# A change to a kernel

A Trainium2 kernel in raw Bass. Each change is traced through the code before it is run; then its result is given, and at the end why.

## The inputs

From the reference program:

~~~python
D_MODEL = 1024
BATCH = 1
SEQ = 512
DEPTH = 2
CHUNK = 64
HEAD_DIM = 64
MIX_WIDTH = D_MODEL
N_HEADS_TOTAL = MIX_WIDTH // HEAD_DIM
SWA_HEADS = N_HEADS_TOTAL // 2
SWA_KV_HEADS = SWA_HEADS // 4
FOX_HEADS = N_HEADS_TOTAL // 4
MLSTM_HEADS = N_HEADS_TOTAL - SWA_HEADS - FOX_HEADS
SWA_Q = SWA_HEADS * HEAD_DIM
SWA_KV = SWA_KV_HEADS * HEAD_DIM
FOX_W = FOX_HEADS * HEAD_DIM
MLSTM_W = MLSTM_HEADS * HEAD_DIM
IN_WIDTH = SWA_Q + 2 * SWA_KV + 3 * FOX_W + FOX_HEADS + 4 * MLSTM_W + 2 * MLSTM_HEADS
WINDOW = 128
WIN_CHUNKS = WINDOW // CHUNK
QBLK = 128
D_FF = 4 * D_MODEL
ROPE_THETA = 10000.0
EPS = 1e-6
SB_HEADS = 4
MLA_HEADS = 4
RWKV_HEADS = 8
SB_WIDTH = SB_HEADS * HEAD_DIM
MLA_WIDTH = MLA_HEADS * HEAD_DIM
RWKV_WIDTH = RWKV_HEADS * HEAD_DIM
MIX_WIDTH_2 = SB_WIDTH + MLA_WIDTH + RWKV_WIDTH
MLA_Q_LORA = 192
MLA_KV_LORA = 128
MLA_NOPE_DIM = 64
MLA_ROPE_DIM = 32
MLA_V_DIM = HEAD_DIM
RWKV_DECAY_LORA = 64
RWKV_AAA_LORA = 64
RWKV_GATE_LORA = 128
def setup_inputs(seed=0):
    out = dict(first_inputs(seed))
    for name, value in second_inputs(seed + 1).items():
        if name != "x":
            out[name + "_2"] = value
    return out
def setup_inputs(seed=0):
    import zlib
    import numpy as np
    out = dict(_drawn_inputs(seed))
    spreads = {}
    factors = {'norm1': 2.889,
     'swa_q_norm': 8.0,
     'swa_k_norm': 8.0,
     'swa_sinks': 8.0,
     'fox_q_norm': 8.0,
     'fox_k_norm': 8.0,
     'mlstm_i_bias': 64.0,
     'mlstm_out_norm': 6.944,
     'mla_q_norm_2': 8.0,
     'mla_kv_norm_2': 8.0,
     'rwkv_w2_2': 4.65,
     'rwkv_a0_2': 7.136,
     'rwkv_gn_g_2': 8.0,
     'rwkv_gn_b_2': 21.49,
     'ffn_conv_b_2': 8.0}
    for name, (base, spread) in spreads.items():
        noise = np.random.default_rng([zlib.crc32(name.encode()), seed]).standard_normal(out[name].shape)
        drawn = base * np.exp(spread * noise) if base else spread * noise
        out[name] = __import__('jax').numpy.asarray(drawn.astype(out[name].dtype))
    for name, factor in factors.items():
        out[name] = (out[name] * factor).astype(out[name].dtype)
    return out
~~~

## The kernel

This version passes the check below. Parts that the changes do not touch are left out, as marked.

~~~python
import numpy as np
import concourse.bass as bass
from concourse import mybir
from collections import namedtuple
from contextlib import ExitStack
NEG = -1.0e30
EPS = 1e-6
A_QK, A_G = 1664, 2572
ALPHA = 4 ** 0.25
CW = {}
def _lay(table, names):
    at = 0
# ... lines 13 to 111 left out
def first_group(l):
    return l * GROUPS_A if l < 2 else 2 * GROUPS_A + (l - 2) * GROUPS_B
def split_plan():
    slot, prev, at_start = [], [], []
# ... lines 116 to 124 left out
        first = []
        if i in (first_group(0) + 11, first_group(1) + 11):
            ring, turn = [1, 2, 0], 0
        elif i in (first_group(2) + 4, first_group(3) + 4):
            ring, turn = [0, 1], 0
        elif i in (first_group(2) + 12, first_group(3) + 12):
# ... lines 131 to 157 left out
    def chunk(key, i, ng):
        nonlocal value
        for g in range(ng):
            if g < ng - 1:
                value += 1
            else:
                for b in range(4):
                    value += 1
                    full[key, b] = value
            used[i + g] = value
        return i + ng
# ... lines 169 to 196 left out
    def __call__(self, key, by=1):
        self[key] = self.get(key, 0) + by
        return self[key]
def turns(*strands):
    strands = list(strands)
    while strands:
        for g in list(strands):
            if next(g, "end") == "end":
                strands.remove(g)
# ... lines 206 to 216 left out
def program(nc, ap):
# ... lines 218 to 220 left out
    with ctx:
        def sb(name, w, dt=f32):
# ... lines 223 to 237 left out
        LN, L2 = two("LN", 2560, "L2", 2048)
        SM = sb("SM", 1400)
        RAW = sb("RAW", 4096)
        HA, H2 = two("HA", 8192, "H2", 8192)
        SC, SPL = two("SC", 12288, "SPL", 12288)
        R, U = two("R", 12288, "Uu", 10240)
# ... lines 244 to 251 left out
        used_at, full_at = product_plan()
# ... lines 253 to 264 left out
        def last(a, n):
            return a.unsqueeze(2).to_broadcast([a.shape[0], a.shape[1], n])
        def v3(a, n):
            return a.rearrange("p (a b) -> p a b", a=n)
        def h4(a):
            return a.rearrange("p (h s) -> p h s", h=4)
        def bank(i, w=512):
            return psum[:, i * 512:i * 512 + w]
        def raw(i):
            return RAW[:, (i % 2) * 2048:(i % 2) * 2048 + stream[i][1]]
        def slot(i):
            if slot_of[i] == 3:
                return U[:, 7168:9216], L2[:, 0:2048]
            o = slot_of[i] * 4096
            return SPL[:, o:o + 2048], SPL[:, o + 2048:o + 4096]
        def Xt(t):
            return X[:, t * 1024:(t + 1) * 1024]
        def Xh(h, t):
            return X[:, t * 1024 + h * 512:t * 1024 + (h + 1) * 512]
        def h2(k):
            return H2[:, k * 1024:k * 1024 + 512], H2[:, k * 1024 + 512:k * 1024 + 1024]
        def u2(i):
# ... lines 287 to 292 stand in the diff
        rms = [SM[:, 1344 + 4 * t:1348 + 4 * t] for t in range(4)]
        roots = SM[:, 1344:1360].rearrange("p (t i) -> p t i", t=4)[:, :, 1]
# ... lines 295 to 301 stand in the diff
        sm_next = 0
# ... lines 303 to 322 left out
        class Unit(namedtuple("Unit", "nh per k0 k1 score val dst sink fq fb n")):
            def blocks(self):
                return (self.k1 - self.k0) // 128
            def scores(self, i):
                b = 2 * i
                ps = psum[:, b * 512:b * 512 + 1024].rearrange("p (h k) -> p h k", h=self.nh)
                return ps[:, :, self.k0:self.k1]
# ... lines 330 to 336 stand in the diff
                rows = slice(64 * (i // 2), 64 * (i // 2) + 64)
                return QT[rows, 2 * p + i % 2, n * 128:(n + 1) * 128], QT[rows, 4, n * 128 - 128 + k0:n * 128 + 128]
            def val(i, b):
# ... lines 340 to 360 stand in the diff
                    SM[:, 1280 + 16 * i:1296 + 16 * i])
        ZT = R[:, 9216:11648].rearrange("p (t c) -> p t c", t=4)
        YB = SC[:, 8192:12288].rearrange("p (t c) -> p t c", t=4)
# ... lines 364 to 374 left out
        UB = [SC[:, 8192 + b * 1024 + 256:8192 + b * 1024 + 769] for b in range(4)]
# ... lines 376 to 378 left out
        def mla(n, m):
            K = (n + 1) * 128
            y0 = 256 + 128 * m
# ... lines 382 to 388 stand in the diff
            o, m = (i - 2) * 2048, 1336 + 16 * (i - 2)
# ... lines 390 to 435 left out
        def tensor(pe):
# ... lines 437 to 441 left out
            def mm(out, l_, r_, start=True, stop=True):
                return pe.matmul(out, l_, r_, start=start, stop=stop)
            def tr(out, i):
                return pe.transpose(out, i, C("ident"))
            def bank_free(b):
                if b in free:
                    pe.wait_ge(*free.pop(b))
            def done_mm(ins):
                ins.then_inc(s.mm, 1)
                at["mm"] += 1
                return at["mm"]
# ... lines 453 to 470 left out
            def from_h2(k):
                pe.wait_ge(s.hl, at["h2"] + k + 1)
                return h2(k)
# ... lines 474 to 532 left out
            def turned_y(src, chunks, banks):
                for c, b in zip(chunks, banks):
# ... lines 535 to 573 stand in the diff
                return (s.ea, n("ea")) if b % 2 else (s.ev, n("ev"))
            def by_add(b):
                return s.xadd, n("xadd")
            def gates(l):
                i = at["group"]
                at["group"] += 1
                hi, lo = slot(i)
                pe.wait_ge(s.lo, i + 1)
# ... lines 582 to 597 left out
            def dense(l, key, acts, kt=(4, 4), tiles=False):
                chunk((*key, 0), len(kt), acts, "T", sets[0], kt=kt, freed=by_add)
                if tiles:
                    by_tiles((*key, 1), acts, sets[1], kt, by_add)
                else:
                    chunk((*key, 1), len(kt), acts, "T", sets[1], kt=kt, freed=by_add)
            def attend(i, u):
# ... lines 605 to 614 left out
                for h in (0, 2, 1, 3) if u.sink is not None else range(u.nh):
                    l_, r_ = u.score(h)
                    ins = pe.matmul(ps[:, h, :], l_, r_, start=u.sink is None, stop=u.sink is not None,
                                    skip_group_check=True)
# ... lines 619 to 621 left out
                yield
# ... lines 623 to 629 stand in the diff
                for g in range(0, len(blocks), 4):
                    b = (b0, b1)[(g // 4) % 2]
                    if g >= 8:
                        if (g // 4) % 2 == 0:
                            pe.wait_ge(s.at_pa[i], n(("at_pa", i)))
                        else:
                            pe.wait_ge(s.at_pv[i], n(("at_pv", i)))
# ... lines 637 to 640 left out
                ng = -(-len(blocks) // 4)
                pe.wait_ge(s.at_pa[i], n(("at_pa", i)))
# ... lines 643 to 653 stand in the diff
            def strand(i, units, lag=0):
                for _ in range(lag):
                    yield
                for u in units:
                    while u.fq is not None and "fox" not in flags:
                        yield
                    while u.fq is None and u.sink is None and "mla" not in flags:
                        yield
                    yield from attend(i, u)
                flags["at", i] = True
# ... lines 664 to 786 left out
            def stick():
                for h in range(4):
# ... lines 789 to 801 left out
                    for kt in range(4):
                        W = 512 - kt * 128
# ... lines 804 to 808 left out
# ... lines 809 to 815 stand in the diff
# ... lines 816 to 1024 left out
            def post(l, t):
# ... lines 1026 to 1033 left out
                for c in range(4):
                    for g, ch in ((0, 0), (1, 1), (0, 1), (1, 0)):
                        i = 2 * t + ch
                        if i:
                            gs = slice(64 * g, 64 * g + 64)
                            Z0 = rk["XN"][(i - 1) // 2][gs, 256 * ((i - 1) % 2) + c * 64:256 * ((i - 1) % 2) + c * 64 + 64]
                            ins = mm(bank(b + g)[64 * ch:64 * ch + 64, c * 64:(c + 1) * 64],
# ... lines 1041 to 1048 stand in the diff
                    pe.wait_ge(s.po_a, 4 * l + t + 1)
# ... lines 1050 to 1052 left out
            def joint(l):
                while ("states", 3) not in flags:
                    yield
# ... lines 1056 to 1065 stand in the diff
                    i = at["group"]
                    at["group"] += 1
                    hi, lo = slot(i)
                    pe.wait_ge(s.lo, i + 1)
                    for k in range(4):
                        ah, al = of_h2(4 * g + k, False)
                        wh, wl = hi[:, k * 512:(k + 1) * 512], lo[:, k * 512:(k + 1) * 512]
# ... lines 1073 to 1098 left out
            for l in range(2):
# ... lines 1100 to 1106 left out
                if l == 0:
# ... lines 1108 to 1121 stand in the diff
                        chunk((l, "up", p, q), 2, of_h2, "F", sets[q], freed=lambda b: (s.fra, n("fra")))
# ... lines 1123 to 1127 left out
            for l in range(2):
# ... lines 1129 to 1145 left out
                turns(latent(l), stick_, strand(2, UNITS_B[2]), strand(3, UNITS_B[3]), features(l),
                      *[prep(l, t) for t in range(4)], scan(l), *[post(l, t) for t in range(4)], joint(l))
# ... lines 1148 to 1154 stand in the diff
                n_up = (4, 4, 3)
                for p in range(3):
                    for q in range(n_up[p]):
                        chunk((2 + l, "up", p, q), 2, of_h2, "F", sets[(4 * p + q) % 2],
                              freed=lambda b: (s.fba, n("fba")) if b < 2 else (s.fbv, n("fbv")))
# ... lines 1160 to 1164 left out
        def vector(v):
# ... lines 1166 to 1169 left out
            def own(ins):
                ins.then_inc(s.v_own, 1)
                v.wait_ge(s.v_own, n("own"))
            def tt(out, a, b, o):
                return v.tensor_tensor(out, a, b, o)
# ... lines 1175 to 1191 left out
            def low_part(j):
                hi, lo = slot(j)
                w = stream[j][1]
                v.wait_ge(s.hi, j + 1)
                tt(lo[:, 0:w], raw(j), hi[:, 0:w].bitcast(f32), ALU.subtract).then_inc(s.lo, 1)
                at["split"] = j + 1
            def low_parts():
                for j in splits_at[at["group"]]:
                    if j >= at["split"]:
                        low_part(j)
                at["group"] += 1
            def low_y(chunks, banks):
                for c, b in zip(chunks, banks):
# ... lines 1205 to 1221 stand in the diff
                def evict(b):
                    if b % 2 == 0:
# ... lines 1224 to 1233 stand in the diff
                low_part(first_group(2 + l) + 12)
            def joint(l):
# ... lines 1236 to 1242 stand in the diff
                    v.wait_ge(s.hh, n("hh"))
                    if gain:
                        stt(lo, bank(c), gain(c), hi.bitcast(f32), ALU.mult, ALU.subtract).then_inc(s.hl, 1)
                    else:
                        tt(lo, bank(c), hi.bitcast(f32), ALU.subtract).then_inc(s.hl, 1)
            def rms_tile(k, t, squares):
                ss, rs, tmp, sq = (rms[t][:, i:i + 1] for i in range(4))
                yield
                v.wait_ge(s.sq, squares)
                own(tt(ss, part[:, 2 * t:2 * t + 1], part[:, 2 * t + 1:2 * t + 2], ALU.add))
                ts(ss, ss, 1.0 / 1024, EPS, ALU.mult, ALU.add).then_inc(s.ss, 1)
                yield
                v.wait_ge(s.rs, 4 * k + t + 1)
                own(newton(rs, ss, tmp))
                tt(sq, rs, rs, ALU.mult).then_inc(s.nr, 1)
# ... lines 1258 to 1358 left out
            def attend(i, u):
# ... lines 1360 to 1374 left out
                elif u.fq is not None:
                    own(tt(ms, mx, u.fq, ALU.add))
                    tt(ms, u.fq, ms, ALU.subtract).then_inc(s.at_n[i], 1)
# ... lines 1378 to 1380 left out
                yield
# ... lines 1382 to 1389 stand in the diff
                    m = min(4, count - g)
                    if (g // 4) % 2:
                        v.wait_ge(s.at_t[i], k)
# ... lines 1393 to 1401 stand in the diff
                for u in units:
                    while u.fq is not None and "fox" not in flags:
                        yield
                    while u.fq is None and u.sink is None and "mla" not in flags:
                        yield
                    yield from attend(i, u)
                    yield
                flags["at", i] = True
            def head(l):
                g0, g1, g2, lfF, ig, lfM, F = (sm_at[x] for x in ("g0", "g1", "g2", "lfF", "ig", "lfM", "F"))
                v.wait_ge(s.par, 16 * (l + 1))
                tt(v3(g0, 4), Z[:, :, 2560:2572], mid(par(PA, P, "gb"), 4), ALU.add).then_inc(s.hd, 1)
# ... lines 1414 to 1428 left out
            def mlstm(l):
# ... lines 1430 to 1512 left out
                for u in range(2):
# ... lines 1514 to 1545 left out
                    tt(HC, NU[:, :, 0:64], last(den, 64), ALU.mult).then_inc(s.ml_x, 1)
# ... lines 1547 to 1551 left out
                    own(newton(rsh, ssh, tmh))
# ... lines 1553 to 1560 stand in the diff
                    if idx % 2 == 0:
                        v.wait_ge(s.qt, k)
# ... lines 1563 to 1569 stand in the diff
                yield
# ... lines 1571 to 1579 left out
                tt(ZT[:, :, 0:192], ZT[:, :, 0:192], last(rs[:, 0:4], 192), ALU.mult).then_inc(s.lt, 1)
                yield
                tt(ZT[:, :, 192:320], ZT[:, :, 192:320], last(rs[:, 4:8], 128), ALU.mult).then_inc(s.lt, 1)
            def stick():
                for h in range(4):
                    for kt in range(4):
                        o, W = off[kt], 512 - kt * 128
                        k = n("st_s")
                        if kt % 2 == 0:
# ... lines 1589 to 1601 stand in the diff
                        t_ = tm[:, off[kt]:off[kt] + W]
                        v.wait_ge(s.st_c, n("st_c"))
                        tt(t_, zs[:, off[kt]:off[kt] + W], bank(kt, W), ALU.subtract).then_inc(s.st_d, 1)
                        v.wait_ge(s.st_d, n("st_d"))
                        ins = tt(t_[:, 0:128], t_[:, 0:128], C("sbadd"), ALU.add)
                        if kt == 3:
# ... lines 1608 to 1614 stand in the diff
                flags["sb"] = True
            def latent(l):
# ... lines 1617 to 1799 left out
            for l in range(2):
# ... lines 1801 to 1819 left out
                while beside:
                    one_turn(beside)
# ... lines 1822 to 1830 stand in the diff
                v.wait_ge(s.nr, 4 * n["norms"])
                for p in range(4):
                    for q in range(2):
                        chunk(2)
                        for b in range(4):
# ... lines 1836 to 1838 left out
                            tt(T, T, T, ALU.mult).then_inc(s.fv, 1)
                            v.wait_ge(s.uh, n("uh"))
                            tt(u2(i)[1], T, u2(i)[0].bitcast(f32), ALU.subtract).then_inc(s.ul, 1)
                    left = dense((l, "down", p), norm="rms" if p == 3 and l == 0 else None, scaled=True)
            for l in range(2):
# ... lines 1844 to 1851 left out
                def shifted(c, b, ub, k):
                    v.wait_ge(s.ea, 20 + 24 * l + k)
                    stt(F_[:, c, :], bank(b), omu(l, c), ub[:, 0:512], ALU.mult, ALU.add).then_inc(s.ev, 1)
                for b in range(2):
                    shifted(12 + b, b, UM[b], 7 + b)
                stick_ = stick()
# ... lines 1858 to 1864 stand in the diff
                turns(latent(l), stick_, strand(2, UNITS_B[2]), strand(3, UNITS_B[3]), features(l),
                      *[prep(l, t) for t in range(4)], scan(l), *[post(l, t) for t in range(4)], first_split_b(l),
# ... lines 1867 to 1872 left out
                UP = [SM[:, 0:514], SM[:, 514:1028]]
# ... lines 1874 to 1892 left out
        def scalar(a):
# ... lines 1894 to 1897 left out
            def act(out, in_, f, bias=None, scale=1.0, acc=None):
                if acc is not None:
                    if bias is not None:
                        return a.activation(out, in_, f, scale=scale, bias=bias, accum_out=acc)
                    return a.activation(out, in_, f, scale=scale, accum_out=acc)
                if bias is not None:
                    return a.activation(out, in_, f, scale=scale, bias=bias)
                return a.activation(out, in_, f, scale=scale)
            def own(ins):
                ins.then_inc(s.a_own, 1)
                a.wait_ge(s.a_own, n("own"))
# ... lines 1909 to 1924 left out
            def high_parts():
                for j in splits_at[at["group"]]:
                    if j >= at["split"]:
                        high_part(j)
                at["group"] += 1
            def high_y(chunks, banks):
                for c, b in zip(chunks, banks):
                    a.wait_ge(s.ht, n("ht"))
                    act(h2(c)[0], bank(b), ACT.Copy).then_inc(s.hh, 1)
            def first_split(l):
                while ("at", 2) not in flags:
                    yield
                a.wait_ge(s.at_y[2], len(UNITS_A[2]) * (l + 1))
                high_part(first_group(l) + 11)
            def first_split_b(l):
# ... lines 1940 to 1942 left out
                high_part(first_group(2 + l) + 12)
# ... lines 1944 to 1962 stand in the diff
                def evict(b):
                    if b % 2:
                        a.wait_ge(s.mm, full_at[key, b])
                        act(dst(b), bank(banks[b], w), ACT.Copy).then_inc(s.ea, 1)
                        n("ea")
                return evict
            def transposed(gain=None):
# ... lines 1970 to 1983 stand in the diff
                yield
            def ln_tile(k, t):
                mv, rs, tmp = (SM[:, 1360 + 8 * t + i:1360 + 8 * t + i + w] for i, w in ((0, 2), (3, 1), (5, 1)))
# ... lines 1987 to 1993 stand in the diff
                    k = n("norms") - 1
                elif norm == "ln":
                    k = n("lns") - 1
                for h in range(2):
                    def add(b, h=h):
# ... lines 1999 to 2009 stand in the diff
                return strands
            def qk_norm(l):
                sm = SM[:, 1000:1216]
                for t in (0, 2, 1, 3):
# ... lines 2014 to 2020 left out
                    act(base[:, 0:1024], Z[:, t, 0:1024], ACT.Square).then_inc(s.n_sq, 1)
# ... lines 2022 to 2038 left out
            def attend(i, u):
# ... lines 2040 to 2049 left out
                for h in range(u.nh):
# ... lines 2051 to 2056 stand in the diff
                    m = min(4, count - g)
                    if (g // 4) % 2 == 0:
                        a.wait_ge(s.at_t[i], k)
# ... lines 2060 to 2065 stand in the diff
                for u in units:
                    while u.fq is not None and "fox" not in flags:
                        yield
                    while u.fq is None and u.sink is None and "mla" not in flags:
                        yield
                    yield from attend(i, u)
                    yield
                flags["at", i] = True
# ... lines 2074 to 2153 left out
            def stick():
                for h in range(4):
                    for kt in range(4):
                        o, W = off[kt], 512 - kt * 128
                        k = n("st_s")
                        if kt % 2:
# ... lines 2160 to 2166 stand in the diff
                    own(act(tm, tm, ACT.Exp, scale=-1.0))
# ... lines 2168 to 2236 left out
            def prep(l, t):
                XN, T1, LT = (rk[x][t] for x in ("XN", "T1", "LT"))
                b0, b1 = 2 * t, 2 * t + 1
                W, U = of_tile(KKv, t), of_tile(kF, t)
# ... lines 2241 to 2300 left out
            for l in range(2):
# ... lines 2302 to 2330 left out
                    one_turn(beside)
# ... lines 2332 to 2341 stand in the diff
                    for q in range(2):
                        chunk(2)
                        for b in range(4):
                            i = p * 8 + q * 4 + b
                            T = tl[i % 4]
                            a.wait_ge(s.mm, full_at[(l, "up", p, q), b])
                            act(T, bank(sets[q][b]), ACT.Relu).then_inc(s.fra, 1)
                            if i >= 10:
                                a.wait_ge(s.mm, full_at[(l, "down", (i - 10) // 8, 1), 3])
                            a.wait_ge(s.fv, n("fv"))
                            act(u2(i)[0], T, ACT.Copy).then_inc(s.uh, 1)
                    left = dense("rms" if p == 3 and l == 0 else None)
            for l in range(2):
# ... lines 2355 to 2363 left out
                def mu_part(key, c, b, ub):
                    a.wait_ge(s.mm, full_at[key])
                    act(ub[:, 1:513], bank(b), ACT.Copy, scale=par(PS, PSM, f"mu_{l}", c, c + 1)).then_inc(s.ea, 1)
                    n("ea")
                for b in range(2):
                    mu_part((2 + l, "mixed", b), 12 + b, b, UM[b])
                for t in range(4):
                    a.wait_ge(s.mm, full_at[2 + l, "mixed", 2 + t])
                    act(ZT[:, t, 352:608], bank(2 + t, 256), ACT.Copy).then_inc(s.ea, 1)
                    n("ea")
                stick_ = stick()
                for c in range(3):
# ... lines 2376 to 2382 stand in the diff
                turns(latent(l), stick_, strand(2, UNITS_B[2]), strand(3, UNITS_B[3]), features(l),
# ... lines 2384 to 2389 left out
                UP = [SM[:, 0:514], SM[:, 514:1028]]
# ... lines 2391 to 2412 left out
        def gpsimd(g):
            n = Tally()
            flags = {}
            def own(ins):
                ins.then_inc(s.g_own, 1)
                g.wait_ge(s.g_own, n("own"))
            def tt(out, a, b, o):
                return g.tensor_tensor(out, a, b, o)
# ... lines 2421 to 2476 left out
            def idle(k, flag):
                for _ in range(k):
                    yield
                flags[flag] = True
# ... lines 2481 to 2487 stand in the diff
                yield
# ... lines 2489 to 2565 left out
                fence()
# ... lines 2567 to 2573 stand in the diff
            def whole(k):
# ... lines 2575 to 2725 left out
~~~

## The check

Each version is built for the chip and then run in the instruction-level simulator with its race detector on. The run must end, and the outputs must be finite and agree with the reference within bounds. A version can fail by a data race, a semaphore race, a deadlock, NaN or inf, wrong values, a read of memory that it has not written, or a refusal by the build. The simulator fills memory that was never written with NaN and refuses most reads of bytes that still belong to an earlier tile.

## Change 1, to the kernel above

~~~diff
--- before.py
+++ after.py
@@ -287,6 +287,7 @@
             o = (i % 10) * 1024
             return U[:, o:o + 512], U[:, o + 512:o + 1024]
         norm_at = [R[:, 2048:3072], R[:, 3072:4096], R[:, 10240:11264], R[:, 11264:12288]]
+        norm_out = [R[:, 1280:2304], R[:, 3852:4876], R[:, 10240:11264], R[:, 11264:12288]]
         part, stats = SM[:, 1336:1344], SM[:, 1304:1352]
         tl = [R[:, 10240 + i * 512:10752 + i * 512] for i in range(4)]
         sets = ([0, 1, 2, 3], [4, 5, 6, 7])
@@ -295,7 +296,7 @@
         def plain_x(c, t):
             return X[:, t * 1024 + c * 128:t * 1024 + (c + 1) * 128]
         Z = R[:, 0:4 * A_G].rearrange("p (t c) -> p t c", t=4)
-        YA = Z[:, :, 0:1024]
+        YA = Z[:, :, 1024:1280]
         QT = HA[:, 0:13 * 512].rearrange("p (c s) -> p c s", c=13)
         QT_ORDER = (0, 4, 1, 2, 3, 5, 7, 6, 8, 9, 11, 10, 12)
         sm_at = {}
@@ -330,7 +331,7 @@
             def probs(self, S_):
                 return S_.rearrange("p (h k) -> p h k", h=self.nh)[:, :, self.k0:self.k1]
             def out(self, i):
-                return bank(2 * i, self.nh * 64).rearrange("p (h d) -> p h d", h=self.nh)
+                return bank(2 * i, self.nh * 64).rearrange("p (c q) -> p c q", q=128)
         def swa(n, p):
             k0 = 0 if n else 128
             def score(i):
@@ -340,21 +341,31 @@
                 v0 = A_QK + 64 * (i // 2)
                 return Z[:, n - (256 - k0) // 128 + 1 + b, v0:v0 + 64]
             return Unit(4, 256, k0, 256, score, val,
-                        YA[:, n, 256 * p:256 * p + 256].rearrange("p (h d) -> p h d", d=64),
+                        [U[:, n * A_G + 512 * p:n * A_G + 512 * p + 512].rearrange("p (c q) -> p c q", c=2)
+                         [:, :, 128 * i:128 * i + 128] for i in range(2)],
                         par(PA, P, "sink", 4 * p, 4 * p + 4), None, None, n)
         def fox(n, m):
             K = (n + 1) * 128
-            v0, y0 = A_QK + 128 + 128 * m, 512 + 128 * m
+            v0 = A_QK + 128 + 128 * m
             return Unit(2, 512, 0, K,
                         lambda i: (QT[64 * i:64 * i + 64, 5 + m, n * 128:(n + 1) * 128],
                                    QT[64 * i:64 * i + 64, 7 + m, 0:K]),
                         lambda i, b: Z[:, b, v0 + 64 * i:v0 + 64 * i + 64],
-                        YA[:, n, y0:y0 + 128].rearrange("p (h d) -> p h d", d=64),
+                        [L2[:, 1024 * m + 512 * i + n * 128:1024 * m + 512 * i + n * 128 + 128].unsqueeze(1)
+                         for i in range(2)],
                         None, sm_at["F"][:, n * 4 + 2 * m:n * 4 + 2 * m + 2], FB[:, 2 * m:2 * m + 2, 0:K], n)
         ua = [swa(n, p) for n in (1, 0) for p in range(2)]
         ua += [fox(n, m) for n in (3, 2) for m in range(2)] + [swa(n, p) for n in (2, 3) for p in range(2)]
         ua += [fox(n, m) for n in (1, 0) for m in range(2)]
         UNITS_A = [ua[i::3] for i in range(3)]
+        def y2(k, t):
+            if k < 4:
+                o = t * A_G + k * 256
+                return U[:, o:o + 128], U[:, o + 128:o + 256]
+            if k < 6:
+                o = (k - 4) * 1024 + t * 128
+                return L2[:, o:o + 128], L2[:, o + 512:o + 640]
+            return tuple(x[:, t * 128:(t + 1) * 128] for x in h2(k))
         AT_S = [0, 2048, 4096]
         def buf_a(i):
             return (SC[:, AT_S[i]:AT_S[i] + 1024], SC[:, AT_S[i] + 1024:AT_S[i] + 2048],
@@ -382,7 +393,7 @@
             return Unit(2, 512, 0, K,
                         lambda i: (QMT[0:96, 2 * m + i, n * 128:(n + 1) * 128], KMT[0:96, 2 * m + i, 0:K]),
                         lambda i, b: VM[:, b, 2 * m + i, :],
-                        YB[:, n, y0:y0 + 128].rearrange("p (h d) -> p h d", d=64), None, None, None, n)
+                        [YB[:, n, y0:y0 + 128].unsqueeze(1)], None, None, None, n)
         ub = [mla(n, m) for n in (3, 2, 1, 0) for m in range(2)]
         UNITS_B = {2: ub[0::2], 3: ub[1::2]}
         def buf_b(i):
@@ -535,39 +546,65 @@
                     for t in range(4):
                         ins = tr(bank(b)[:, t * 128:(t + 1) * 128], src(c, t))
                     ins.then_inc(s.ht, 1)
-            def out_tile(b):
+            def out_tile(b, first=False, parts=None):
+                parts = parts or (lambda k: tuple(x[:, b * 128:(b + 1) * 128] for x in h2(k)))
                 i = at["group"]
                 hi, lo = slot(i)
                 if b == 0:
                     pe.wait_ge(s.lo, i + 1)
-                sl = slice(b * 128, (b + 1) * 128)
                 for k in range(4):
-                    ah, al = from_h2(k) if b == 0 else h2(k)
+                    if first:
+                        from_h2(k)
+                    ah, al = parts(k)
                     wh, wl = hi[:, k * 512:(k + 1) * 512], lo[:, k * 512:(k + 1) * 512]
-                    mm(bank(sets[0][b]), ah[:, sl], wh, k == 0, False)
-                    mm(bank(sets[0][b]), ah[:, sl], wl, False, False)
-                    ins = mm(bank(sets[0][b]), al[:, sl], wh, False, False)
+                    mm(bank(sets[0][b]), ah, wh, k == 0, False)
+                    mm(bank(sets[0][b]), ah, wl, False, False)
+                    ins = mm(bank(sets[0][b]), al, wh, False, False)
                 if b == 3:
                     assert done_mm(ins) == used_at[i]
                     at["group"] += 1
-            def out_rest(key):
+            def out_rest(key, turned, parts):
                 i = at["group"]
                 at["group"] += 1
                 hi, lo = slot(i)
                 pe.wait_ge(s.lo, i + 1)
                 for b in range(4):
-                    sl = slice(b * 128, (b + 1) * 128)
                     for k in range(4):
-                        ah, al = from_h2(4 + k) if b == 0 else h2(4 + k)
+                        if b == 0 and 4 + k in turned:
+                            from_h2(4 + k)
+                        ah, al = parts(4 + k, b)
                         wh, wl = hi[:, k * 512:(k + 1) * 512], lo[:, k * 512:(k + 1) * 512]
-                        mm(bank(sets[0][b]), ah[:, sl], wh, False, False)
-                        mm(bank(sets[0][b]), ah[:, sl], wl, False, False)
-                        ins = mm(bank(sets[0][b]), al[:, sl], wh, False, k == 3)
+                        mm(bank(sets[0][b]), ah, wh, False, False)
+                        mm(bank(sets[0][b]), ah, wl, False, False)
+                        ins = mm(bank(sets[0][b]), al, wh, False, k == 3)
                     assert done_mm(ins) == full_at[(*key, 0), b]
                 assert at["mm"] == used_at[i]
                 for b in range(4):
                     free[sets[0][b]] = by_add(b)
-                    free[sets[1][b]] = (s.hl, at["h2"] + sets[1][b] + 1)
+                    if sets[1][b] in turned:
+                        free[sets[1][b]] = (s.hl, at["h2"] + sets[1][b] + 1)
+            def out_columns(key, parts):
+                for g in range(2):
+                    i = at["group"]
+                    at["group"] += 1
+                    hi, lo = slot(i)
+                    pe.wait_ge(s.lo, i + 1)
+                    for b in range(4):
+                        if g == 0:
+                            bank_free(sets[1][b])
+                        for k in range(4):
+                            ah, al = parts(4 * g + k, b)
+                            wh, wl = hi[:, k * 512:(k + 1) * 512], lo[:, k * 512:(k + 1) * 512]
+                            mm(bank(sets[1][b]), ah, wh, g == 0 and k == 0, False)
+                            mm(bank(sets[1][b]), ah, wl, False, False)
+                            ins = mm(bank(sets[1][b]), al, wh, False, g == 1 and k == 3)
+                        if g == 1:
+                            assert done_mm(ins) == full_at[(*key, 1), b]
+                        elif b == 3:
+                            done_mm(ins)
+                    assert at["mm"] == used_at[i]
+                for b in range(4):
+                    free[sets[1][b]] = by_add(b)
             def of_h2(k, wait=True):
                 return from_h2(k) if wait else h2(k)
             def by_turns(b):
@@ -623,7 +660,8 @@
                 yield
                 yield
                 yield
-                pe.wait_ge(s.at_e[i], n(("at_e", i)))
+                yield
+                pe.wait_ge(s.at_pv[i], n(("at_pv", i)))
                 S = u.probs(bufs(i, u)[0])
                 PT = bufs(i, u)[1]
                 blocks = [S[:, h, b * 128:(b + 1) * 128] for h in range(u.nh) for b in range(u.blocks())]
@@ -643,11 +681,14 @@
                 if ng >= 2:
                     pe.wait_ge(s.at_pv[i], n(("at_pv", i)))
                 nb = u.blocks()
-                for h in range(u.nh):
+                for c in range(u.nh // 2):
                     for b in range(nb):
-                        q = h * nb + b
-                        ins = mm(bank(b0)[:, h * 64:(h + 1) * 64], PT[:, q * 128:(q + 1) * 128], u.val(h, b), b == 0,
-                                 b == nb - 1)
+                        for h in (2 * c, 2 * c + 1):
+                            q = h * nb + b
+                            half = 64 * (h % 2)
+                            ins = pe.matmul(bank(b0)[half:half + 64, c * 128:(c + 1) * 128], u.val(h, b),
+                                            PT[:, q * 128:(q + 1) * 128], start=b == 0, stop=b == nb - 1,
+                                            skip_group_check=True)
                 ins.then_inc(s.at_o[i], 1)
                 yield
                 yield
@@ -809,7 +850,6 @@
                         n("st_d")
                         if kt % 2:
                             yield
-                    yield
                     pe.wait_ge(s.st_e, n("st_e"))
                     pe.wait_ge(s.st_d, n["st_d"])
                     for qt in range(4):
@@ -1041,8 +1081,9 @@
                                      rk["T1"][t][gs, 256 * ch + c * 64:256 * ch + (c + 1) * 64], Z0)
                 ins.then_inc(s.sc_y, 1)
                 yield
-                yield
-                yield
+                if t < 2:
+                    yield
+                    yield
                 if t == 1:
                     pe.wait_ge(s.po_z, 4 * l + 1)
                 elif t:
@@ -1056,10 +1097,10 @@
                 at["h2"] = n("h2", 8) - 8
                 pe.wait_ge(s.sc_k, 6 * l + 6)
                 pe.wait_ge(s.po_z, 4 * l + 2)
-                turned_y(lambda c, t: YB[:, t, c * 128:(c + 1) * 128], range(4), sets[0])
+                turned_y(lambda c, t: YB[:, t, c * 128:(c + 1) * 128], (0, 1), (0, 1))
                 for b in range(3):
                     yield
-                    out_tile(b)
+                    out_tile(b, first=b == 0)
             def mixed(l):
                 banks = [0, 1, 2, 3, 4, 5]
                 for g in range(2):
@@ -1108,14 +1149,12 @@
                     pe.wait_ge(s.cst, 16)
                 mixer_a(l)
                 fence()
-                at["h2"] = n("h2", 8) - 8
-                turned_y(lambda c, t: YA[:, t, c * 128:(c + 1) * 128], range(4), sets[1])
-                out_tile(0)
-                turned_y(lambda c, t: YA[:, t, c * 128:(c + 1) * 128], range(4, 8), sets[1])
-                for b in range(1, 4):
-                    out_tile(b)
-                out_rest((l, "out"))
-                chunk((l, "out", 1), 2, of_h2, "T", sets[1], freed=by_add)
+                at["h2"] = n("h2", 2) - 8
+                turned_y(lambda c, t: YA[:, t, c * 128 - 768:c * 128 - 640], (6, 7), (6, 7))
+                for b in range(4):
+                    out_tile(b, parts=lambda k: y2(k, b))
+                out_rest((l, "out"), (6, 7), y2)
+                out_columns((l, "out"), y2)
                 transposed(plain_x, added)
                 for p in range(4):
                     for q in range(2):
@@ -1148,7 +1187,7 @@
                 fence()
                 turned_y(lambda c, t: YB[:, t, c * 128:(c + 1) * 128], range(4, 8), sets[1])
                 out_tile(3)
-                out_rest((2 + l, "out"))
+                out_rest((2 + l, "out"), (4, 5, 6, 7), lambda k, b: tuple(x[:, b * 128:(b + 1) * 128] for x in h2(k)))
                 by_tiles((2 + l, "out", 1), of_h2, sets[1], (4, 4), by_add)
                 n("lns")
                 transposed(plain_x, normed)
@@ -1205,17 +1244,19 @@
                     hi, lo = h2(c)
                     v.wait_ge(s.hh, n("hh"))
                     tt(lo, bank(b), hi.bitcast(f32), ALU.subtract).then_inc(s.hl, 1)
-            def chunk(ng, evict=None, tiles=False):
+            def chunk(ng, evict=None, tiles=False, late=False):
                 while at["owed"]:
                     at["owed"] -= 1
                     low_parts()
                 for g in range(ng):
                     if tiles and g == 1:
                         at["owed"] += 1
-                    else:
+                    elif not late:
                         low_parts()
                     for b in range(4):
                         one_turn(beside)
+                        if late and b == 1:
+                            low_parts()
                         if evict and g == ng - 1:
                             evict(b)
             def by_turns(key, banks, dst, w=512):
@@ -1224,10 +1265,6 @@
                         v.wait_ge(s.mm, full_at[key, b])
                         v.tensor_copy(dst(b), bank(banks[b], w)).then_inc(s.ev, 1)
                 return evict
-            def first_split(l):
-                while ("at", 2) not in flags:
-                    yield
-                low_part(first_group(l) + 11)
             def first_split_b(l):
                 while not flags.keys() >= {("post", 0), ("post", 1)}:
                     yield
@@ -1236,7 +1273,12 @@
                 while ("states", 3) not in flags:
                     yield
                 yield
-                low_y(range(4), sets[0])
+                low_y((0, 1), (0, 1))
+                for m in range(2):
+                    hi, lo = h2(2 + m)
+                    v.wait_ge(s.hh, n("hh"))
+                    tt(v3(lo, 4), YB[:, :, 256 + 128 * m:384 + 128 * m], v3(hi, 4).bitcast(f32),
+                       ALU.subtract).then_inc(s.hl, 1)
             def transposed(gain=None):
                 for c in range(8):
                     hi, lo = h2(c)
@@ -1382,8 +1424,9 @@
                 v.wait_ge(s.at_e[i], n(("at_e", i)))
                 if u.sink is not None:
                     own(tt(den, den, es, ALU.add))
-                v.reciprocal(den, den).then_inc(s.v_own, 1)
-                inverse = n("own")
+                own(v.reciprocal(den, den))
+                tt(S, S, last(den, u.k1 - u.k0), ALU.mult).then_inc(s.at_pv[i], 1)
+                yield
                 count = u.nh * u.blocks()
                 for g in range(0, count, 4):
                     k = n(("at_t", i))
@@ -1393,9 +1436,9 @@
                         v.tensor_copy(PT[:, g * 128:(g + m) * 128], bank(2 * i + 1, m * 128)).then_inc(s.at_pv[i], 1)
                 yield
                 yield
-                v.wait_ge(s.at_o[i], n(("at_o", i)))
-                v.wait_ge(s.v_own, inverse)
-                tt(u.dst, u.out(i), last(den, 64), ALU.mult).then_inc(s.at_y[i], 1)
+                if len(u.dst) == 2:
+                    v.wait_ge(s.at_e[i], n(("at_e", i)))
+                    tt(u.dst[1], u.out(i), u.dst[0].bitcast(f32), ALU.subtract).then_inc(s.at_y[i], 1)
             def strand(i, units, lag=0):
                 for _ in range(lag):
                     yield
@@ -1553,8 +1596,8 @@
                     yield
                     own(tt(HC, HC, last(rsh, 64), ALU.mult))
                     own(tt(v3(HCf, 2), v3(HCf, 2), mid(par(PA, P, "on"), 2), ALU.mult))
-                    tt(YA[:, 2 * u:2 * u + 2, 768:1024], v3(HCf, 2), Z[:, 2 * u:2 * u + 2, A_QK + 640:A_QK + 896],
-                       ALU.mult)
+                    own(tt(YA[:, 2 * u:2 * u + 2, :], v3(HCf, 2), Z[:, 2 * u:2 * u + 2, A_QK + 640:A_QK + 896],
+                           ALU.mult))
             def mixer_a(l):
                 for idx, c in enumerate(QT_ORDER):
                     k = n("qt")
@@ -1563,7 +1606,7 @@
                         sc = 0.125 if c in (0, 1, 2, 3, 5, 6, 11, 12) else 1.0
                         ts(QT[:, c, :], bank(idx % 8), sc, None, ALU.mult, None).then_inc(s.qv, 1)
                 flags.clear()
-                turns(head(l), *[strand(i, UNITS_A[i], lag=2 * i) for i in range(3)], first_split(l))
+                turns(head(l), *[strand(i, UNITS_A[i], lag=2 * i) for i in range(3)])
             def latent_norm(l):
                 ss, rs, tmp = (SM[:, 1312 + 8 * i:1320 + 8 * i] for i in range(3))
                 sq = YB[:, :, 256:576]
@@ -1589,13 +1632,13 @@
                             v.wait_ge(s.st_s, k)
                             v.tensor_copy(zs[:, o:o + W], bank(kt, W)).then_inc(s.st_z, 1)
                     yield
-                    yield
                     v.wait_ge(s.st_t, n("st_t"))
                     own(stt(lk, zs, 0.0, tm, ALU.max, ALU.add))
                     for kt in range(4):
                         d = lk[:, off[kt]:off[kt] + 128]
                         ins = tt(d, d, C("sbm"), ALU.mult)
                     ins.then_inc(s.st_l, 1)
+                    yield
                     yield
                     for kt in range(4):
                         W = 512 - kt * 128
@@ -1608,7 +1651,6 @@
                             ins.then_inc(s.st_x, 1)
                         if kt % 2:
                             yield
-                    yield
                     v.wait_ge(s.st_o, n("st_o"))
                     v.tensor_copy(YB[:, :, h * 64:(h + 1) * 64], v3(bank(3, 256), 4)).then_inc(s.st_y, 1)
                     yield
@@ -1822,9 +1864,9 @@
                 fence()
                 mixer_a(l)
                 fence()
-                low_y(range(4), sets[1])
+                low_part(first_group(l) + 11)
+                low_y((6, 7), (6, 7))
                 low_part(first_group(l) + 12)
-                low_y(range(4, 8), sets[1])
                 left = dense((l, "out"), norm="rms")
                 transposed(lambda c: par(PS, PSM, f"n2_{l}", c, c + 1))
                 turns(*left)
@@ -1858,7 +1900,7 @@
                 for c in range(3):
                     if c == 0:
                         beside += [stick_, latent_norm(l)]
-                    chunk(2, lambda b: shifted(4 * c + b, sets[1][b], UB[b], 13 + 4 * c + b))
+                    chunk(2, lambda b: shifted(4 * c + b, sets[1][b], UB[b], 13 + 4 * c + b), late=True)
                 beside.clear()
                 fence()
                 flags.clear()
@@ -1944,19 +1986,24 @@
             def joint(l):
                 while ("states", 3) not in flags:
                     yield
-                high_y(range(4), sets[0])
+                high_y((0, 1), (0, 1))
+                for m in range(2):
+                    act(v3(h2(2 + m)[0], 4), YB[:, :, 256 + 128 * m:384 + 128 * m], ACT.Copy).then_inc(s.hh, 1)
+                yield
                 high_part(first_group(2 + l) + 13)
-            def chunk(ng, evict=None, tiles=False):
+            def chunk(ng, evict=None, tiles=False, late=False):
                 while at["owed"]:
                     at["owed"] -= 1
                     high_parts()
                 for g in range(ng):
                     if tiles and g == 1:
                         at["owed"] += 1
-                    else:
+                    elif not late:
                         high_parts()
                     for b in range(4):
                         one_turn(beside)
+                        if late and b == 1:
+                            high_parts()
                         if evict and g == ng - 1:
                             evict(b)
             def by_turns(key, banks, dst, w=512):
@@ -1970,14 +2017,14 @@
                 for c in range(8):
                     a.wait_ge(s.ht, n("ht"))
                     act(h2(c)[0], bank(c), ACT.Copy, scale=gain(c) if gain else 1.0).then_inc(s.hh, 1)
-            def square(h, t):
-                act(norm_at[t][:, h * 512:(h + 1) * 512], Xh(h, t), ACT.Square,
+            def square(h, t, to=norm_at):
+                act(to[t][:, h * 512:(h + 1) * 512], Xh(h, t), ACT.Square,
                     acc=part[:, 2 * t + h:2 * t + h + 1]).then_inc(s.sq, 1)
-            def rms_tile(k, t, x=None):
+            def rms_tile(k, t, x=None, to=norm_at):
                 ss, rs, tmp = (rms[t][:, i:i + 1] for i in range(3))
                 if x:
                     a.wait_ge(s.xadd, x)
-                    square(1, t)
+                    square(1, t, to)
                     yield
                 a.wait_ge(s.ss, 4 * k + t + 1)
                 rsqrt0(rs, ss, tmp).then_inc(s.rs, 1)
@@ -1987,7 +2034,7 @@
                 a.wait_ge(s.ln_m, 4 * k + t + 1)
                 own(act(tmp, mv[:, 1:2], ACT.Ln, bias=C("eps", 1, 2)))
                 act(rs, tmp, ACT.Exp, scale=-0.5).then_inc(s.ln_r, 1)
-            def dense(norm=None):
+            def dense(norm=None, to=norm_at):
                 strands = []
                 k = 0
                 if norm == "rms":
@@ -1999,11 +2046,11 @@
                         x = n("xadd")
                         if norm == "rms" and h == 0:
                             a.wait_ge(s.xadd, x)
-                            square(h, b)
+                            square(h, b, to)
                         if norm == "ln" and h == 1:
                             ln_tile(k, b)
                         if norm == "rms" and h == 1:
-                            strands.append(rms_tile(k, b, x))
+                            strands.append(rms_tile(k, b, x, to))
                         if b < 3:
                             one_turn(strands)
                     chunk(2, add, norm == "ln" and h == 1)
@@ -2051,6 +2098,7 @@
                     ins = act(S[:, h, :], logits[:, h, :], ACT.Exp, bias=ms[:, h:h + 1], acc=den[:, h:h + 1])
                 ins.then_inc(s.at_e[i], 1)
                 yield
+                yield
                 count = u.nh * u.blocks()
                 for g in range(0, count, 4):
                     k = n(("at_t", i))
@@ -2060,6 +2108,8 @@
                         act(PT[:, g * 128:(g + m) * 128], bank(2 * i, m * 128), ACT.Copy).then_inc(s.at_pa[i], 1)
                 yield
                 yield
+                a.wait_ge(s.at_o[i], n(("at_o", i)))
+                act(u.dst[0], u.out(i), ACT.Copy).then_inc(s.at_e[i] if len(u.dst) == 2 else s.at_y[i], 1)
             def strand(i, units, lag=0):
                 for _ in range(lag):
                     yield
@@ -2160,7 +2210,6 @@
                             a.wait_ge(s.st_s, k)
                             act(zs[:, o:o + W], bank(kt, W), ACT.Copy).then_inc(s.st_za, 1)
                             n("st_za")
-                    yield
                     a.wait_ge(s.st_z, n("st_z", 2))
                     a.wait_ge(s.st_za, n["st_za"])
                     own(act(tm, zs, ACT.Abs))
@@ -2332,10 +2381,9 @@
                 fence()
                 mixer_a(l)
                 fence()
-                high_y(range(4), sets[1])
+                high_y((6, 7), (6, 7))
                 high_part(first_group(l) + 12)
-                high_y(range(4, 8), sets[1])
-                left = dense("rms")
+                left = dense("rms", norm_out)
                 transposed(lambda c: par(PS, PSM, f"n2_{l}", c, c + 1))
                 turns(*left)
                 for p in range(4):
@@ -2376,7 +2424,7 @@
                     if c == 0:
                         a.wait_ge(s.ea, n["ea"])
                         beside += [stick_, latent_norm(l)]
-                    chunk(2, lambda b: mu_part(((2 + l, "r", c), b), 4 * c + b, sets[1][b], UB[b]))
+                    chunk(2, lambda b: mu_part(((2 + l, "r", c), b), 4 * c + b, sets[1][b], UB[b]), late=True)
                 beside.clear()
                 fence()
                 flags.clear()
@@ -2481,7 +2529,7 @@
             def strand(i):
                 while "mla" not in flags:
                     yield
-                yield from idle(28, ("at", i))
+                yield from idle(32, ("at", i))
             def features(l):
                 while "sb" not in flags:
                     yield
@@ -2567,7 +2615,7 @@
             for l in range(2):
                 fence()
                 flags.clear()
-                turns(latent(l), idle(4, "sb"), strand(2), strand(3), features(l), *[prep(l, t) for t in range(4)],
+                turns(latent(l), idle(0, "sb"), strand(2), strand(3), features(l), *[prep(l, t) for t in range(4)],
                       scan(l), *[post(l, t) for t in range(4)])
                 fence()
         def sync(sp):
~~~

### Trace

1. Hunks in order.
 - `norm_out`: views of R[1280:2304] and R[3852:4876], plus the two old ones.
 - `YA`: moved to Z columns 1024:1280.
 - `Unit.out`: viewed as (c, 128).
 - `swa`/`fox`/`mla` `dst`: lists of transposed targets in U, L2, YB. `y2` is the reader.
 - PE: `out_tile`, `out_rest`, new `out_columns`. `attend` waits `at_pv` instead of `at_e`, with a transposed PV product in bank 2i.
 - PE: stick and post yields change. `joint` turns two chunks, and A's output turns 6 and 7.
 - Vector: `chunk(late)`. `first_split` goes and `low_part(+11)` follows the fence. `joint` subtracts from YB.
 - Vector: `attend` scales S and writes `dst[1]`. The YA write is owned. Stick yields shift.
 - Scalar: `joint`, `late`, a `to` argument, `attend` writes `dst[0]`, stick yield.
 - Pool: idle 28→32 and 4→0.

2. Is U at stride A_G a legal home? `two("R", 12288, "Uu", 10240)` and `Z = R[:, 0:4 * A_G]` fit two views of one memory, although `two` is left out. On that reading U[n·2572+512p : +512] is Z row n, columns 512p to 512p+512. The last end is 7716+1024=8740, under 10240. Old YA occupied columns 0:1024 of the same rows in the same phase, so those q/k columns were already dead once QT was evicted.

3. Writer against reader. For `swa`, chunk c with i=0 lands at n·A_G+512p+256c, and i=1 lands 128 higher. `y2(k,t)` reads t·A_G+256k and +128, so k=2p+c agrees. For `fox`, i=0 is L2[1024m+128n] and i=1 is 512 higher. `y2` reads (k-4)·1024+128t and +512, so k=4+m agrees. Chunks 6 and 7 read YA at c·128-768, giving 0:128 and 128:256. Heads sit at 128c+64(h%2)=64h, the old feature order.

4. Is the new PV product legal and does it accumulate correctly? The output is `bank(b0)[half:half+64, c*128:(c+1)*128]`, with lhsT `val` [128,64] and rhs PT [128,128]. Head 2c covers quadrants 0 and 1, head 2c+1 quadrants 2 and 3. At c=0, b=0 both heads start; b=1 adds. By the Trainium skill's PSUM page a start clears bits over the bank for only the quadrants written, so the second head cannot clear the first. At c=1 the start clears bits of c=0, which is finished; data stays. All matmuls use K=128, so no differing row tiles meet in the bank.

5. Attend's counts for a swa unit with 8 blocks. Vector increments `at_pv` once for the scaling and once for the odd copy. PE waits once before the transposes and once under `if ng >= 2`. With four or fewer blocks both sides count one. `at_e`: scalar +1 after exp and +1 after `dst[0]`; vector waits twice, in that order. For mla (len 1) scalar's copy increments `at_y`, and `at_e` keeps one increment and one wait. `at_o` is now consumed by scalar alone, once per unit.

6. Could bank 2i collide? Scalar reads it after `at_o`, and vector only after the later `at_e`, so the readers are serial. PE's guard before the next scores is in lines 605 to 614, left out; the `at_y` increment still comes from the last reader in both forms.

7. Vector no longer waits `at_o` for mla. Could it overwrite S or PT early? The next unit's scores follow the prior PV matmuls on PE, which complete in program order, and the PT copies wait `at_t`. That chain covers it.

8. Fox targets in L2. FB's home is left out; [2m+i, 128n] has the shape of a 4×512 block, and whether FB lies in LN is not printed. If it does, unit n destroys block n, which units with smaller n do not read. `ua` runs n=3,2 before 1,0. The tight case is fox(2,0) in strand 0 beside fox(3,0) in strand 1, both held by the "fox" flag. Vector reads FB for both before fox(2,0)'s scaling, several turns ahead of its target writes; scalar's write waits `at_o`, which follows that `at_pv`. Ordered. Slot 3 also covers L2 and U[7168:9216]. Its assignments are left out; the printed A ring at +11 is `[1, 2, 0]`, so the output groups avoid it.

9. `norm_out` during the output. Row 0 holds live data in 0:1280 and the scratch is 1280:2304. Row 1 starts at 2572, live to 3852, and the scratch is 3852:4876. Row 2 starts at 5144, past it. The scratch at 10240 lies past row 3's live end, 8996. Old `norm_at[0]` would have met row 1; the new one does not.

10. Output counts. `n("h2", 2) - 8` gives base-6; k=6 waits base+1 and k=7 base+2, matching two `hl` increments. `out_columns` counts one at g=0 and four at g=1, as `product_plan` does. Its banks 6 and 7 are released by `free` through `hl`. Bank 4 and 5 users precede the fence.

11. Splits 11 and 12. Scalar's `first_split` still waits `at_y[2]`, now incremented by vector after both target writes. Vector takes `low_part(11)` then low_y then 12; scalar takes high_y then 12. PE needs lo 11 for `out_tile(0)` and lo 12 for `out_rest`. No cycle.

12. `joint` in B. `hh` order is chunks 0,1,2,3 on both engines, and `hl` counts 4, with 4 more later, making 8. Banks 2 and 3 lose their turn, yet the explicit `sc_k` and `po_z` waits stand before the products. Scalar rereads YB it wrote itself, after `ht` waits that follow many round trips. `h2(2+m)` viewed by fours matches YB's four tiles.

13. `late=True`: could the group being computed lack its split? `splits_at` is left out. Both engines move their half to b==1 alike, and at g=0 this precedes the next group's first eviction. A lookahead of at least one closes it. Stick yields fall on all three engines; 28→32 is one extra yield for each of four mla units.

14. YA now covers chunk 8 and chunk 9 of the natural layout. Would mlstm's second pass still need them? The factor 0.125 on chunks 11 and 12 fits k there, leaving 9 as a q used only through QT. Lines 1430 to 1512 are left out.

15. Weighing: no printed line yields a fault. If FB lies in LN, the case taken in step 8, the riskiest new access is fox's write over L2 beside other strands' FB reads, closed by `pe.wait_ge(s.at_pv[i], n(("at_pv", i)))` ahead of `at_o`. The remaining risk is a turn-order deadlock or a hidden reader of Z 1024:1280. The forecast is a pass.

Verdict before the run: it passes the check (chance of passing: 76 in 100).

### Result

The version passed the check. It also gave the right result on a Trainium2 chip.

## Why change 1 passed

A near version failed with a data race:

~~~text
RaceCondition: Single-core race (core 0)
READ(Uu) without proper synchronization with prior op WRITE(R) which is Activation instruction #194, but this READ is only synchronized with Activation instructions through #191.
Prior Instruction I-22648 : ACT Activation wait:S[s_xadd]>=2 out=[dt.float32@R_set+3072:[[12288, 128], [1, 512]], dt.float32@SM_set+1338:[[1400, 128], [1, 1]]] in=[dt.float32@X_set+1024:[[4096, 128], [1, 512]], 0, 1, 0] func=ActivationFunctionType.Square  update:S[s_sq]++1
[cut]
~~~

From that version to this one (the hunks that bear on the fault; 3 others are left out):

~~~diff
--- before.py
+++ after.py
@@ -288,4 +288,5 @@
             return U[:, o:o + 512], U[:, o + 512:o + 1024]
         norm_at = [R[:, 2048:3072], R[:, 3072:4096], R[:, 10240:11264], R[:, 11264:12288]]
+        norm_out = [R[:, 1280:2304], R[:, 3852:4876], R[:, 10240:11264], R[:, 11264:12288]]
         part, stats = SM[:, 1336:1344], SM[:, 1304:1352]
         tl = [R[:, 10240 + i * 512:10752 + i * 512] for i in range(4)]
@@ -2046,9 +2047,9 @@
                         if norm == "rms" and h == 0:
                             a.wait_ge(s.xadd, x)
-                            square(h, b)
+                            square(h, b, to)
                         if norm == "ln" and h == 1:
                             ln_tile(k, b)
                         if norm == "rms" and h == 1:
-                            strands.append(rms_tile(k, b, x))
+                            strands.append(rms_tile(k, b, x, to))
                         if b < 3:
                             one_turn(strands)
~~~

The easiest break was the RMS scratch. In layer A's output, scalar squares tile t as soon as its first-half `xadd` arrives, while PE still computes the second column half. `out_columns` now reads its stationary parts for k = 0 to 3 straight from `U[:, o:o + 128], U[:, o + 128:o + 256]`, with `o = t * A_G + k * 256`. Row 1 therefore stays live over 2572:3596 until those matmuls finish.

`norm_out` keeps the scratch clear. 1280:2304 lies after row 0's attention columns and `YA` (0:1280). 3852:4876 lies after row 1's (2572:3852) and before row 2 at 5144.

The near version kept `norm_at`. Its message names a `Square` with `wait:S[s_xadd]>=2` writing R at 3072, 512 wide, with accumulator 1338 = 1336 + 2·1. That is `square(0, 1)` into `norm_at[1]`. It overlaps y2(1,1) in 3072:3084, all of y2(2,1), 3084:3340, and y2(3,1) up to 3584. The reader, named only as Uu, is likely an `out_columns` matmul.

Earlier, the removed `chunk((l, "out", 1), 2, of_h2, ...)` read only h2 copies, so `norm_at` could reuse R. The deciding rule comes from message and code: reads of Uu and writes of R on overlapping bytes need an order.

The trace in hindsight. Step 9 decided it, with the row bounds 1280, 2572, 3852 and 5144 recounted as right. It named only the overlap of `norm_at[0]`; the near version's message names `norm_at[1]`, which also meets row 1. Step 15 ranked the L2 write as riskiest instead.

Step 2's shared memory of R and Uu was a guess that the message confirms. FB's home (step 8), the split lookahead (step 13) and the second mlstm pass (step 14) rested on left-out lines or a guess. The pass settles that the check meets no fault there, not the assumed layouts; the correct result on the chip was reported separately.

To carry over. When a product's operands are read in place instead of from a copy, recheck every scratch view of that memory that another engine writes before the last such read, by its actual column ranges.
